# A change to a kernel

A Trainium2 kernel in Tile. Each change is traced through the code before it is run; then its result is given, and at the end why.

## The inputs

From the reference program:

~~~python
D_MODEL = 1024
BATCH = 1
SEQ = 1024
DEPTH = 1
DEC_BATCH = 8
DEC_SEQ = 4
PAST_LEN = 8192
PAGE_SIZE = 128
A_WIDTH = D_MODEL // 2
A_GROUPS = 4
A_GROUP_DIM = A_WIDTH // A_GROUPS
CHUNK = 128
B_HEADS = 8
HEAD_DIM = 64
B_WIDTH = B_HEADS * HEAD_DIM
KV_HEADS = 2
GQA = B_HEADS // KV_HEADS
BLOCK = 64
N_SELECT = 16
WINDOW = 512
CMP_HIDDEN = HEAD_DIM
N_KV_SLOTS = 6
N_PAGED_SLOTS = 4
QBLOCK = 128
D_FF = ((8 * D_MODEL // 3) + 127) // 128 * 128
CONV_W = 3
EPS = 1e-6
NEG = -1e30
FORCE_SCORE = 1e4
PAD_POS = -(2 ** 30)
KV_COLS = N_KV_SLOTS * KV_HEADS * HEAD_DIM
IN_COLS = 2 * A_WIDTH + B_WIDTH + KV_COLS + 3 * B_HEADS + 2 * D_MODEL
SPLIT_IDX = (2 * A_WIDTH, 2 * A_WIDTH + B_WIDTH, 2 * A_WIDTH + B_WIDTH + KV_COLS,
             2 * A_WIDTH + B_WIDTH + KV_COLS + 3 * B_HEADS)
kernel_name = "hybrid_gmlp_nsa_convffn_adaln_step"
~~~

The reference program's inputs, by name, type and shape:

~~~text
x_prompt: float32 [1, 1024, 1024]
x_sample: float32 [8, 4, 1024]
cache_kv: float32 [1, 640, 128, 4, 2, 64]
state_kv_win: float32 [1, 8, 512, 2, 2, 64]
state_ffn_conv: float32 [1, 8, 2, 5632]
page_table: int32 [8, 64]
c_prompt: float32 [1, 1024]
c_sample: float32 [8, 1024]
w_ada: float32 [1, 1024, 6144]
b_ada: float32 [1, 6144]
g_norm1: float32 [1, 1024]
w_in: float32 [1, 1024, 4376]
ln_v_g: float32 [1, 512]
ln_v_b: float32 [1, 512]
w_spatial: float32 [1, 4, 128, 128]
b_spatial: float32 [1, 4, 128]
cmp_pe: float32 [1, 2, 64, 64]
cmp_w1: float32 [1, 2, 64, 64, 64]
cmp_b1: float32 [1, 2, 64]
cmp_w2: float32 [1, 2, 64, 64]
cmp_b2: float32 [1, 2, 64]
w_branch_a: float32 [1, 512, 1024]
w_branch_b: float32 [1, 512, 1024]
w_out: float32 [1, 1024, 1024]
g_norm2: float32 [1, 1024]
w_up: float32 [1, 1024, 5632]
w_conv: float32 [1, 3, 5632]
b_conv: float32 [1, 5632]
w_down: float32 [1, 2816, 1024]
g_final: float32 [1024]
~~~

## The kernel

This version passes the check below. Parts that the changes do not touch are left out, as marked.

~~~python
from contextlib import ExitStack
import concourse.bass as bass
import concourse.tile as tile
from concourse import mybir
F32 = mybir.dt.float32
F32R = mybir.dt.float32r
BF = mybir.dt.bfloat16
I32 = mybir.dt.int32
AF = mybir.ActivationFunctionType
OP = mybir.AluOpType
AX = mybir.AxisListType
PSUM = bass.MemoryType.PSUM
R = 1056
NP = 1024
CH = ((0, 384), (384, 768), (768, 1056))
HR, HB = 528, 264
EPS = 1e-6
NEG = -1e30
AHEAD = 2
S2, S3 = 4, 2
EARLY = 8
TILES = (4, 5, 1, 6, 0, 7, 2, 3)
YP = (0, 1, 3, 5, 7), (2, 5)
VD = (0, 2, 4, 6, 8)
SCALE = {1: "dppd", 2: "ppddppdd"}
THIRD = (0, 1)
class TP:
    count = 0
    def __init__(self, pool):
        self.pool = pool
    def __call__(self, shape, dt=F32, tag=None, bufs=None):
        TP.count += 1
        kw = {"name": f"t{TP.count}"}
        if tag is not None:
            kw["tag"] = tag
            kw["bufs"] = bufs
        return self.pool.tile(shape, dt, **kw)
    def release(self):
        self.pool.release()
def step_kernel(tc, A):
    nc = tc.nc
    sync, act, dve, pool, pe = nc.sync, nc.scalar, nc.vector, nc.gpsimd, nc.tensor
    def mm(out, lhsT, rhs, start, stop):
        return pe.matmul(out, lhsT, rhs, start=start, stop=stop)
    def behind(ins):
        queue = ExitStack()
        for i in ins:
            queue.enter_context(tc.issue_after(i.ins))
        return queue
    def new_pool(name, side=None):
        kw = {} if side is None else {"side": side}
        return TP(tc.alloc_tile_pool(name=name, bufs=1, reuse_waits="tile", **kw))
    dram = TP(tc.alloc_tile_pool(name="dram", bufs=1, space=bass.MemoryType.DRAM))
    def psum_pool(n):
        return TP(tc.alloc_tile_pool(name=f"psum{n}", bufs=1, reuse_waits="tile", space=PSUM))
    psum = psum_pool(0)
    def pA():
        return psum([128, 512], F32, "A", 4)
    def pT():
        return psum([128, 512], F32, "T", 2)
    def pU():
        return psum([128, 512], F32, "U", 2)
    def pD():
        return psum([128, 2, 512], F32, "D", 2)
    def pM():
        return psum([128, 512], F32, "M", 4)
    C = new_pool("consts")
    C2 = new_pool("consts2", "right")
    S = new_pool("slots")
    NS = 24
    def slot(dt=F32):
        return S([128, R], dt, "S", NS)
# ... lines 73 to 106 left out
    def part(shift, mask):
        a = tmpi([128, 1], I32)
        dve.tensor_scalar(a, pi, shift, mask, op0=OP.logical_shift_right, op1=OP.bitwise_and)
        f = tmpi([128, 1])
        dve.tensor_copy(f, a)
        return f
    def col(shift, mask, n=128):
        a = tmpi([128, n], I32)
        dve.tensor_scalar(a, ci[:, 0:n], shift, mask, op0=OP.logical_shift_right, op1=OP.bitwise_and)
        f = tmpi([128, n])
        dve.tensor_copy(f, a)
        return f
# ... lines 119 to 158 left out
    W = new_pool("weights", "right")
    wq, RAWS = sync, 4
    R1 = new_pool("r1", "right")
    R0 = new_pool("r0")
    hblk = R1([32, 2, 64])
    pool.memset(hblk, 1.0)
    pool.affine_select(out=hblk, in_=hblk, pattern=[[-16, 2], [0, 64]], compare_op=OP.is_ge,
                       fill=0.0, base=0, channel_multiplier=1)
    pool.affine_select(out=hblk, in_=hblk, pattern=[[16, 2], [0, 64]], compare_op=OP.is_ge,
                       fill=0.0, base=15, channel_multiplier=-1)
    cT = R0([128, 8, 9])
    sync.dma_start(cT, A["cT"])
    X = R0([128, 8, R])
    xs = [X[:, k] for k in range(8)]
    def x_load(c):
        a, b = CH[c]
        for k in (0, 4):
            sync.dma_start(X[:, k:k + 4, a:b], A["xT"][k:k + 4, :, a:b].rearrange("k p r -> p k r"))
    x_load(0)
    bada = C2([128, 48])
    act.dma_start(bada, A["b_ada"])
# ... lines 180 to 182 left out
    dve.memset(sc, 0.0)
    th = R0([128, 8, 9])
    act.activation(th, cT, AF.Tanh, scale=0.5)
    dve.tensor_scalar(th, th, 0.5, 0.5, op0=OP.mult, op1=OP.add)
    dve.tensor_tensor(sc[:, :, 0:9], th, cT, op=OP.mult)
    mod = C([128, 48, 9])
    WP = 524
    def ada_load(ch, raw, per, queue):
        tiles = []
        for p0 in range(0, 8, per):
            t = raw()
            queue.dma_start(t, A["w_ada"][ch][:, p0 * 512:(p0 + per) * 512])
            tiles.append(t)
        return tiles
    def ada_chunk(ch, tiles, per, own, bank, bank2):
        ps = bank()
        for h in range(2):
            for g in range(4):
                k = 4 * h + g
                mm(ps[32 * g:32 * g + 32], sc[:, k], tiles[k // per][:, (k % per) * 512:(k % per + 1) * 512],
                   h == 0, h == 1)
        modev = own()
        yield act.copy(modev, ps)
        pt = bank2()
        v = pt[:, 0:64].rearrange("p (f c) -> p f c", c=16)
        for f in range(4):
            mm(v[:, f, 0:9], modev[:, f * 128:(f + 1) * 128], rep[:, 0:9], True, True)
        dve.tensor_tensor(mod[:, ch * 4:ch * 4 + 4], v[:, :, 0:9],
                          bada[:, ch * 4:ch * 4 + 4, None].to_broadcast([128, 4, 9]), op=OP.add)
    def mod_scale(which, norm, f=0, n=8):
        m = C([128, n, 9])
        dve.tensor_scalar(m, mod[:, which * 8 + f:which * 8 + f + n], 1.0, None, op0=OP.add)
        dve.tensor_tensor(m, m, g123[:, norm, f:f + n, None].to_broadcast([128, n, 9]), op=OP.mult)
        return m
    def row_sums(pv, ts):
        w = ts[0].shape[1]
        for i in range(-(-w // 128)):
            n = min(128, w - 128 * i)
            for k, t in enumerate(ts):
                m = mm(pv[0:n, i:i + 1], t[:, 128 * i:128 * i + n], ones, k == 0, k == len(ts) - 1)
        return m
    def rstd_rows(acc, a, b, pv=None):
        w = b - a
        m1 = None
        if pv is None:
            pv = pT()
            m1 = row_sums(pv, [acc])
        nt = -(-w // 128)
        v = C([128, 4], F32, "rs", 3)
        dve.memset(v, 1.0)
        full = w // 128
        dve.tensor_scalar(v[:, 0:full], pv[:, 0:full], 1.0 / 1024, EPS, op0=OP.mult, op1=OP.add)
        if full < nt:
            n = w - 128 * full
            dve.tensor_scalar(v[0:n, full:nt], pv[0:n, full:nt], 1.0 / 1024, EPS, op0=OP.mult, op1=OP.add)
        y = newton_rsqrt(v, 4)
        pr = pU()
        for i in range(nt):
            n = min(128, w - 128 * i)
            m2 = pe.transpose(pr[:, 128 * i:128 * i + n], y[0:n, i:i + 1].to_broadcast([n, 128]), ident[0:n, 0:n])
        return pr[:, 0:w], m1, m2
    def newton_rsqrt(v, n):
        y = C([128, n], F32, f"rs_y{n}", 3)
        t = C([128, n], F32, f"rs_t{n}", 3)
        act.activation(t, v, AF.Sqrt)
        dve.reciprocal(y, t)
        dve.tensor_tensor(t, y, y, op=OP.mult)
        dve.tensor_tensor(t, t, v, op=OP.mult)
        dve.tensor_scalar(t, t, -0.5, 1.5, op0=OP.mult, op1=OP.add)
        dve.tensor_tensor(y, y, t, op=OP.mult)
        return y
    def modulate(t, f, scale, shift, a, b, eng=dve):
        e = min(b, NP) - a
        act.activation(t[:, 0:e], t[:, 0:e], AF.Identity, scale=scale[:, f, 0:1], bias=shift[:, f, 0:1])
        if b > NP:
            ts = t[:, e:b - a].rearrange("p (b t) -> p b t", t=4)
            eng.tensor_tensor(ts, ts, scale[:, f, 1:9, None].to_broadcast([128, 8, 4]), op=OP.mult)
            eng.tensor_tensor(ts, ts, shift[:, f, 1:9, None].to_broadcast([128, 8, 4]), op=OP.add)
    def split(t, hi, lo):
        act.copy(hi, t)
        dve.tensor_tensor(lo, t, hi.bitcast(F32), op=OP.subtract)
    RB = R0([128, R])
    def x_stats(c):
        a, b = CH[c]
        sq = [R0([128, 384], F32, "sq", 8)[:, 0:b - a] for k in range(8)]
        for k in range(8):
            act.activation(sq[k], xs[k][:, a:b], AF.Square)
            if k:
                dve.tensor_tensor(sq[0], sq[0], sq[k], op=OP.add)
        pv = pT()
        row_sums(pv, sq[0:1])
        act.copy(RB[:, a:b], rstd_rows(None, a, b, pv)[0])
    def x_mult(c):
        a, b = CH[c]
        for k in range(8):
            (pool if k % 3 == 2 else dve).tensor_tensor(xs[k][:, a:b], xs[k][:, a:b], RB[:, a:b], op=OP.mult)
    def wload(src, n):
        raw = W([128, WP], F32, "raw", RAWS)[:, 0:n]
        wq.dma_start(raw, src)
        hi = W([128, WP], F32R, "hi", 4)[:, 0:n]
        lo = W([128, WP], F32R, "lo", 4)[:, 0:n]
        split(raw, hi, lo)
        return hi, lo
    def rows_weights(ch):
        return [wload(A["w_rows"][ch][:, p0 * 262:(p0 + 2) * 262], 524) for p0 in range(0, 8, 2)]
    half = lambda: slot()[:, 0:1024]
    early = {ch: ada_load(ch, half, 2, sync) for ch in (0, 2, 1, 3)}
    wr = rows_weights(2)
    x_load(1)
    x_load(2)
    x_stats(0)
    x_mult(0)
    for ch in (0, 2, 1, 3):
        for _ in ada_chunk(ch, early[ch], 2, lambda: slot()[:, 0:512], pU, pT):
            pass
    ptab = C2([8, 64], I32)
    act.dma_start(ptab, A["pt"])
    dve.tensor_scalar(ptab, ptab, 0, 639, op0=OP.max, op1=OP.min)
    w1s = [slot() for _ in range(4)]
    for i in range(4):
        sync.dma_start(w1s[i][:, 0:1024], A["w1"][:, i * 8:(i + 1) * 8].rearrange("p d c -> p (d c)"))
    pec = R1([128, 32, 2])
    act.dma_start(pec, A["pe"])
    w2 = C2([128, 2, 64])
    dve.memset(w2, 0.0)
    for s in range(2):
        act.dma_start(w2[64 * s:64 * s + 64, s], A["w2"][64 * s:64 * s + 64])
    b1 = C2([128, 1])
    act.dma_start(b1, A["b1"])
    b2k = C2([128, 1])
    for h in range(2):
        act.dma_start(b2k[64 * h:64 * h + 64], A["b2"][0:64])
    b2v = C2([128, 2, 64])
    act.dma_start(b2v, bass.AP(tensor=A["b2"].tensor, offset=A["b2"].offset + 64, ap=[[0, 128], [0, 2], [1, 64]]))
    wq = act
    A1 = [mod_scale(1, 0, f, 4) for f in (0, 4)]
    B1 = mod[:, 0:8]
    hh = [slot(F32R) for _ in range(8)]
    hl = [slot(F32R) for _ in range(8)]
    def h_tile(k, a, b):
        t = xs[k][:, a:b]
        e = min(b, NP) - a
        if k % 3 == 1:
            act.activation(t[:, 0:e], t[:, 0:e], AF.Identity, scale=A1[k // 4][:, k % 4, 0:1], bias=B1[:, k, 0:1])
        else:
            dve.tensor_scalar(t[:, 0:e], t[:, 0:e], A1[k // 4][:, k % 4, 0:1], B1[:, k, 0:1], op0=OP.mult, op1=OP.add)
        if b > NP:
            ts = t[:, e:b - a].rearrange("p (b t) -> p b t", t=4)
            dve.tensor_tensor(ts, ts, A1[k // 4][:, k % 4, 1:9, None].to_broadcast([128, 8, 4]), op=OP.mult)
            dve.tensor_tensor(ts, ts, B1[:, k, 1:9, None].to_broadcast([128, 8, 4]), op=OP.add)
        hi = act.copy(hh[k][:, a:b], t)
        return hi, (pool if k % 3 == 2 else dve).tensor_tensor(hl[k][:, a:b], t, hh[k][:, a:b].bitcast(F32),
                                                                 op=OP.subtract)
    def weights_t(src, K):
        hi, lo = [], []
        for p0 in range(0, K, 4):
            n = min(4, K - p0)
            a, b = wload(src[:, p0 * 128:(p0 + n) * 128], n * 128)
            for i in range(n):
                hi.append(a[:, i * 128:(i + 1) * 128])
                lo.append(b[:, i * 128:(i + 1) * 128])
        return hi, lo
    def products(w, xh, xl, a, b, evac, behind=(), bank=pA):
        ps = bank()[:, 0:b - a]
        K = len(xh)
        for k in reversed(range(K)):
            with ExitStack() as queue:
                for step, ins in behind:
                    if K - 1 - k >= step:
                        queue.enter_context(tc.issue_after(ins.ins))
                mm(ps, w[0][k], xh[k][:, a:b], k == K - 1, False)
                mm(ps, w[0][k], xl[k][:, a:b], False, False)
                mm(ps, w[1][k], xh[k][:, a:b], False, k == 0)
        evac(a, b, ps)
    def dense(src, K, xh, xl, evac, load_weights=weights_t):
        w = load_weights(src, K)
        for a, b in CH:
            products(w, xh, xl, a, b, evac)
    def after(t):
        dve.tensor_copy(t[0:1, 0:1], G[0:1, 6, 12:13])
        return t
    G = C2([128, 9, 24])
    vs_new = C2([128, 256])
    dve.memset(vs_new, 0.0)
    def rows(ch, steps=[(tt, k) for tt in range(9) for k in range(8)]):
        hi, lo = [], []
        for a, b in wr:
            for i in range(2):
                hi.append(a[:, i * 262:(i + 1) * 262])
                lo.append(b[:, i * 262:(i + 1) * 262])
        banks = {}
        for tt, k in steps:
            n = 128 if tt < 8 else 32
            c0 = tt * 128
            x0 = min(c0, R - 128)
            if k == 0:
                banks[tt] = pA()[:, 0:262]
            ps = banks[tt]
            mm(ps, hh[k][:, x0:x0 + 128], hi[k], k == 0, False)
            mm(ps, hh[k][:, x0:x0 + 128], lo[k], False, False)
            mm(ps, hl[k][:, x0:x0 + 128], hi[k], False, k == 7)
            if k < 7:
                continue
            ps = ps[c0 - x0:128]
            dve.tensor_copy(G[0:n, tt, 6 * ch:6 * ch + 6], ps[:, 256:262])
            if ch < 2:
                if ch == 0 and tt in VD:
                    dve.tensor_copy(vn[tt][:, ch * 256:(ch + 1) * 256], ps[:, 0:256])
                else:
                    act.copy(vn[tt][:, ch * 256:(ch + 1) * 256], ps[:, 0:256])
                if ch == 1:
                    act.activation(vn[tt], vn[tt], AF.Gelu_apprx_tanh)
                continue
            rk = R1([128, 256], F32, "rk", 3)[0:n]
            act.copy(rk, ps[:, 0:256])
            pool.dma_start(A["o_rows"][ch - 2][c0:c0 + n], rk)
            if ch == 3:
                if tt == 8:
                    dve.tensor_copy(vs_new[0:32], rk)
                continue
            if tt < 8:
                v = rk.rearrange("p (s h e d) -> p s h e d", s=2, h=2, e=2)
                for be in range(2):
                    for dh in range(2):
                        (dve if dh else pool).tensor_copy(
                            xb[64 * dh:64 * dh + 64, :, :, 2 * tt + be, :].rearrange("p d s h -> p s h d"),
                            v[64 * be:64 * be + 64, :, :, dh, :])
    LATE = 9
    KC, VC = slot(), slot()
    kc_of = lambda b: KC[:, b * 128:(b + 1) * 128]
    vc_of = lambda b: VC[:, b * 128:(b + 1) * 128]
    def w1(d, s):
        return w1s[d // 8][:, (d % 8) * 128 + 64 * s:(d % 8) * 128 + 64 * s + 64]
    b1t = C2([128, 1])
    pages, starts, freed = ([], []), [], {}
    def load_pages(items, after=None, share=(1, 4, 6), depth=2):
        for n in range(0, len(items), 4):
            i = items[n][2]
            own = len(starts) % 8 in share
            queue, kind = (act, mybir.EngineType.Activation) if own else (sync, mybir.EngineType.SP)
            before = pages[own]
            def load():
                return nc.values_load_multi_w_load_instructions(
                    ptab[i // 64:i // 64 + 1, i % 64:i % 64 + 4], engines=[kind],
                    min_val=0, max_val=639, skip_runtime_bounds_check_because="the table was clamped on chip")[1]
            with ExitStack() as order:
                if len(before) >= depth:
                    order.enter_context(tc.issue_after(before[-depth].ins))
                if own and after is not None:
                    order.enter_context(tc.issue_after(after.ins))
                rs = load()
            for (dst, src, _), r in zip(items[n:n + 4], rs):
                d = queue.dma_start(dst, src[bass.ds(r, 1)].rearrange("g p c -> p (g c)"))
            before.append(d)
# ... lines 437 to 439 left out
    def compress_load(n):
        b, half = n // 2, n % 2
        home = "b" if n >= LATE and n % 2 else "a"
        st = (R2B if home == "b" else PG)([128, 32, 256], F32, "st", 1)
        load_pages([(st[:, i], A["pcmp"], b * 64 + half * 32 + i) for i in range(32)], freed.get(home),
                   () if n == 5 else (1, 4, 6))
        paged[n] = st, home
    def compress(n):
        if n not in paged:
            compress_load(n)
        st, home = paged.pop(n)
        ps = pU()
        for d in range(32):
            for s in range(2):
                m = mm(ps[64 * s:64 * s + 64, 0:128], w1(d, s),
                       st[:, :, s * 128 + 4 * d:s * 128 + 4 * d + 4], d == 0, d == 31)
            if d == 0 and hidden:
                compress_end(m)
        return n, ps, home
    def compress_act(n, ps, home):
        g = PG([128, 2, 64], F32, "g", 1)
        freed[home] = act.activation(g.rearrange("p h n -> p n h"), ps[:, 0:128].rearrange("p (n h) -> p n h", h=2),
                                     AF.Gelu_apprx_tanh, bias=b1t)
        hidden.append((n, g))
    def compress_end(m=None):
        n, g = hidden.pop()
        b, half = n // 2, n % 2
        q0 = 64 * half
        pt = (pT if n >= 14 else pU)()
        with behind([m] if m else []):
            for h in range(2):
                mm(pt[64 * h:64 * h + 64, 0:64], w2[:, 0], g[:, h], True, True)
            for h in range(2):
                mm(pt[q0:q0 + 64, 64 + 64 * h:128 + 64 * h], g[:, h], w2[:, 1], True, True)
        with tc.high_priority() if n >= 14 else ExitStack():
            dve.tensor_scalar(kc_of(b)[:, 64 * half:64 * half + 64], pt[:, 0:64], b2k, None, op0=OP.add)
            dve.tensor_tensor(vc_of(b)[q0:q0 + 64], pt[q0:q0 + 64, 64:192],
                              b2v[q0:q0 + 64].rearrange("p h d -> p (h d)"), op=OP.add)
    last = []
    xc = R1([128, 32, 2, 33])
    xb = xc[:, :, :, 0:32].rearrange("p d s (n h) -> p d s n h", h=2)
    pool.tensor_copy(xc[:, :, :, 32], pec)
    for c in range(3):
        with behind(last):
            for k in range(8):
                last = h_tile(k, *CH[c])
        if c < 2:
            x_stats(c + 1)
            x_mult(c + 1)
        rows(2, [(tt, k) for h in (range(4), range(4, 8)) for tt in range(3 * c, 3 * c + 3) for k in h])
    R0.release()
    PG = new_pool("pages")
    with behind(last):
        wr = rows_weights(3)
    rows(3)
    wr = rows_weights(0)
    first = compress(0)
    kcb = C2([128, 2, 16])
    dve.memset(kcb, 0.0)
    vcb = C2([128, 4, 128])
    dve.memset(vcb, 0.0)
    ps = pU()
    for d in range(32):
        for s in range(2):
            mm(ps[64 * s:64 * s + 64, 0:33], w1(d, s), xc[:, d, s], d == 0, d == 31)
    dve.tensor_tensor(b1t, ps[:, 32:33], b1, op=OP.add)
    gp = R1([128, 32])
    act.activation(gp.rearrange("p (h n) -> p n h", h=2), ps[:, 0:32].rearrange("p (n h) -> p n h", h=2),
                   AF.Gelu_apprx_tanh, bias=b1t)
    pt = pT()
    for h in range(2):
        mm(pt[64 * h:64 * h + 64, 0:16], w2[0:64, 0], gp[0:64, 16 * h:16 * h + 16], True, True)
    for h in range(2):
        dve.tensor_scalar(kcb[64 * h:64 * h + 64, h], pt[64 * h:64 * h + 64, 0:16],
                          b2k[64 * h:64 * h + 64], None, op0=OP.add)
    pt = pT()
    mm(pt[0:32, 0:64], gp[64:128], w2[64:128, 1], True, True)
    vt = R1([32, 64])
    dve.tensor_tensor(vt, pt[0:32, 0:64], b2v[0:32, 0], op=OP.add)
    for j in range(4):
        dve.tensor_tensor(vcb[32 * j:32 * j + 32, j].rearrange("p (h d) -> p h d", h=2),
                          vt[:, None, :].to_broadcast([32, 2, 64]), hblk, op=OP.mult)
    compress_act(*first)
    R1.release()
    RV = new_pool("rv", "right")
    RV2 = new_pool("rv2", "right")
    vn = [RV([128, 512]) for _ in range(8)] + [RV([32, 512])]
    lng = after(RV2([128, 512], F32, "sg", 2))
    lnb = after(RV2([128, 512], F32, "sg", 2))
    sync.dma_start(lng, bass.AP(tensor=A["ln"].tensor, offset=A["ln"].offset, ap=[[0, 128], [1, 512]]))
    sync.dma_start(lnb, bass.AP(tensor=A["ln"].tensor, offset=A["ln"].offset + 512, ap=[[0, 128], [1, 512]]))
    wspf = after(RV2([128, 512]))
    wsp = wspf.rearrange("p (g t) -> p g t", g=4)
    sync.dma_start(wsp, A["wspT"])
    pool.affine_select(out=wsp, in_=wsp, pattern=[[0, 4], [1, 128]], compare_op=OP.is_ge,
                       fill=0.0, base=0, channel_multiplier=-1)
    bspf = after(RV2([128, 512]))
    bsp = bspf.rearrange("p (g t) -> p g t", g=4)
    sync.dma_start(bsp, bass.AP(tensor=A["b_sp"].tensor, offset=A["b_sp"].offset,
                                ap=[[0, 128], [128, 4], [1, 128]]))
    wsp4 = RV2([32, 4, 4])
    for b in range(8):
        sync.dma_start(wsp4[4 * b:4 * b + 4], A["wspT"][0:4, :, 0:4])
    wsps = RV2([32, 4, 8, 4])
    for g in range(4):
        dve.tensor_tensor(wsps[:, g], wsp4[:, g, None, :].to_broadcast([32, 8, 4]),
                          tri32[0:32].rearrange("p (b t) -> p b t", t=4), op=OP.mult)
    rows(0)
    wr = rows_weights(1)
    compress_act(*compress(1))
    rows(1)
    compress_act(*compress(2))
    mv = RV2([128, 9, 2])
    dve.memset(mv, 1.0)
    for tt in range(9):
        n = 128 if tt < 8 else 32
        st = RV2([128, 6], F32, "bn", 2)[0:n]
        dve.bn_stats(st, vn[tt])
        dve.bn_aggr(mv[0:n, tt], st)
    vv = C2([128, 9])
    dve.tensor_scalar(vv, mv[:, :, 1], EPS, None, op0=OP.add)
    y = newton_rsqrt(vv, 9)
    for tt in range(9):
        n = 128 if tt < 8 else 32
        dve.tensor_scalar(vn[tt], vn[tt], mv[0:n, tt, 0:1], y[0:n, tt:tt + 1],
                          op0=OP.subtract, op1=OP.mult)
        dve.tensor_tensor(vn[tt], vn[tt], lng[0:n], op=OP.mult)
        dve.tensor_tensor(vn[tt], vn[tt], lnb[0:n], op=OP.add)
    sync.dma_start(A["o_vch"], vn[8])
    act.activation(G[:, 0:8], G[:, 0:8], AF.Tanh, scale=0.5)
    act.activation(G[0:32, 8], G[0:32, 8], AF.Tanh, scale=0.5)
    dve.tensor_scalar(G[:, 0:8], G[:, 0:8], 0.5, 0.5, op0=OP.mult, op1=OP.add)
    dve.tensor_scalar(G[0:32, 8], G[0:32, 8], 0.5, 0.5, op0=OP.mult, op1=OP.add)
    sig_d = dram([16, 128, R])
    stored = []
    def merge_gate(j, sg):
        dense(A["w_t"][10 + j], 8, hh, hl,
              lambda a, b, ps, sg=sg: act.activation(sg[:, a:b], ps, AF.Tanh, scale=0.5))
        dve.tensor_scalar(sg, sg, 0.5, 0.5, op0=OP.mult, op1=OP.add)
        stored.append(pool.dma_start(sig_d[j], sg))
        return sg
    ya_d = dram([4, 128, R])
    for j in range(4):
        u = slot()
        dense(A["w_t"][j], 8, hh, hl,
              lambda a, b, ps, u=u: act.activation(u[:, a:b], ps, AF.Gelu_apprx_tanh))
        for s in range(3):
# ... lines 587 to 589 left out
            if s < 2:
                for i in range(4):
                    mm(ps[:, 128 * i:128 * i + 128], vn[4 * s + i][:, 128 * j:128 * j + 128], wsp[:, j], True, True)
                dve.tensor_tensor(tmp.rearrange("p (i t) -> p i t", t=128),
                                  ps.rearrange("p (i t) -> p i t", t=128),
                                  bsp[:, j, None, :].to_broadcast([128, 4, 128]), op=OP.add)
            else:
                mm(ps[:, 0:32], vn[8][:, 128 * j:128 * j + 128], wsps[:, j].rearrange("p b t -> p (b t)"), True, True)
                dve.tensor_tensor(tmp[:, 0:32].rearrange("p (b t) -> p b t", t=4),
                                  ps[:, 0:32].rearrange("p (b t) -> p b t", t=4),
                                  bsp[:, j, None, 0:4].to_broadcast([128, 8, 4]), op=OP.add)
            uc = u[:, 512 * s:512 * s + w]
            pool.tensor_tensor(uc, uc, tmp[:, 0:w], op=OP.mult)
        sync.dma_start(ya_d[j], u)
        if j % 2:
            compress_act(*compress(3 + j // 2))
# ... lines 606 to 608 left out
    QB = C2([128, 8, 2, 4, 4])
    dve.memset(QB, 0.0)
    k_new = C2([128, 2, 32])
    def query(j):
        q = slot()
        dense(A["w_t"][4 + j], 8, hh, hl,
              lambda a, b, ps, t=q: act.mul(t[:, a:b], ps, 0.125))
        for h in range(2):
            dve.tensor_copy(QB[64 * h:64 * h + 64, :, h, :, j],
                            q[64 * h:64 * h + 64, NP:R].rearrange("p (b t) -> p b t", t=4))
        pool.dma_start(q_d[j], q)
    kr_of = []
    def key(j):
        kr = slot()
        kr_of.append(kr)
        dense(A["w_t"][8 + j], 8, hh, hl, lambda a, b, ps, t=kr: act.copy(t[:, a:b], ps))
        dve.tensor_copy(k_new[:, j], kr[:, NP:R])
        pool.dma_start(A["o_k"][j], kr)
        if j == 1:
            for b in range(8):
                pool.dma_start(A["o_wsk"][b][:, 508:512], kr[:, NP + 4 * b:NP + 4 * b + 4])
    GR = C2([128, 2, 3])
    GS = C2([128, 8])
    MB = C2([128, 8, 32])
    YCW = C2([128, 2, 128])
    def small(w, tag, bufs):
        return C2([128, w], F32, tag, bufs)
    def blocks(gr, bank):
# ... lines 637 to 639 left out
        dve.tensor_tensor(gt, pt[:, 0:24].rearrange("p (b h) -> p b h", h=8),
                          head01[:, None, :].to_broadcast([128, 3, 8]), op=OP.mult)
        dve.tensor_reduce(GR[:, gr], gt, axis=AX.X, op=OP.add)
        g4 = small(4, "pg", 1)
# ... lines 644 to 651 left out
        su = small(1, "ps", 3)
        act.activation(p, ps[:, 0:128], AF.Exp, bias=nm, accum_out=su)
        r = small(1, "ps", 3)
        dve.tensor_scalar(r, su, 1e-30, None, op0=OP.max)
# ... lines 656 to 663 left out
        MA = small(128, "pa", 3)
# ... lines 665 to 677 left out
        pct = small(128, "pa", 3)
        act.copy(pct, pt[:, 0:128])
        yield 6
        pt = bank()
# ... lines 682 to 715 left out
    KX = new_pool("kx", "right")
    R3 = new_pool("r3", "right")
    KH, KL = [], []
    def key_tiles(j):
        k0, k1 = slot(F32R), slot(F32R)
        l0, l1 = slot(F32R), KX([128, NP], F32R) if j else slot(F32R)
        f = kr_of[j][:, 0:NP]
        for h, k, l in ((0, k0, l0), (1, k1, l1)):
            own, other = slice(64 * h, 64 * h + 64), slice(64 - 64 * h, 128 - 64 * h)
            act.copy(k[own, 0:NP], f[own])
            act.copy(k[other, 0:NP], f[own])
            dve.tensor_tensor(l[own, 0:NP], f[own], k[own, 0:NP].bitcast(F32), op=OP.subtract)
            dve.tensor_copy(l[other, 0:NP], l[own, 0:NP].bitcast(F32))
        KH.append((k0, k1))
        KL.append((l0, l1))
    def queries(i, l):
        c0 = 128 * i
        qs = slot(F32R)
        dve.tensor_copy(qs[0:1, 0:1], l[0:1, 0:1].bitcast(F32))
        for j in range(4):
            q = qt[j][:, c0:c0 + 128]
            for h in range(2):
                own, other = slice(64 * h, 64 * h + 64), slice(64 - 64 * h, 128 - 64 * h)
                c = (4 * h + j) * 128
                act.copy(qs[own, c:c + 128], q[own])
                dve.tensor_tensor(qs[other, c:c + 128], q[own], qs[own, c:c + 128].bitcast(F32), op=OP.subtract)
        return qs
    key_tiles(0)
    key_tiles(1)
    qt = [slot() for _ in range(4)]
    for j in range(4):
        sync.dma_start(qt[j], q_d[j])
    VV = [slot(), slot()]
    for i in range(2):
        sync.dma_start(VV[i][:, 0:1024].rearrange("p (k c) -> p k c", c=256),
                       A["o_rows"][1][512 * i:512 * i + 512].rearrange("(k p) c -> p k c", p=128))
    compress_act(*compress(14))
# ... lines 753 to 761 left out
    def page_buffer():
        n = len(uses)
        uses.append(None)
        assert n < 4 or uses[n - 4] is not None
        return n, R3S([128, 4, 4, 256], F32, f"st{n % 4}", 1), uses[n - 4] if n >= 4 else None
    YS = R3([128, 8, 32])
    near = {}
    def near_scores(gr):
        use, st, _ = page_buffer()
        st = st.rearrange("p a b c -> p (a b c)")
        wk = st[:, 0:2048].rearrange("p (b n) -> p b n", b=4)
        wv = st[:, 2048:4096].rearrange("p (b k c) -> p b k c", b=4, c=128)
        sync.dma_start(wk, A["wk"][4 * gr:4 * gr + 4].rearrange("b p n -> p b n"))
        for i in range(4):
            sync.dma_start(wv[:, i], A["wv"][4 * gr + i].rearrange("(k p) c -> p k c", p=128))
        ps = pM()
        for i in range(4):
# ... lines 779 to 789 left out
        su = R3([128, 1], F32, "sm1", 8)
        act.activation(s, s, AF.Exp, bias=nm, accum_out=su)
        dve.reciprocal(su, su)
        dve.tensor_scalar(s, s, su, GR[:, gr, 2:3], op0=OP.mult, op1=OP.mult)
        near[gr] = use, wv, s
    def near_turn(gr):
        use, wv, s = near[gr]
        pst = R3([128, 640], F32, "pst", 2)
        pt = pM()
        for k in range(4):
            pe.transpose(pt[:, 128 * k:128 * k + 128], s[:, 128 * k:128 * k + 128], ident)
        act.copy(pst[:, 0:512], pt)
        pt = pM()
        pe.transpose(pt[0:32, 0:128], s[:, 512:544], ident)
        pool.memset(pst[:, 512:640], 0.0)
        dve.tensor_copy(pst[0:32, 512:640], pt[0:32, 0:128])
        near[gr] = use, wv, pst
# ... lines 807 to 827 left out
        use, st, after = page_buffer()
# ... lines 829 to 846 left out
    def sel_turn(n, s):
        pst = R3([128, 640], F32, "pst", 2)
        pt = pM()
        for k in range(4):
            pe.transpose(pt[:, 128 * k:128 * k + 128], s[:, 128 * k:128 * k + 128], ident)
        dve.tensor_copy(pst[:, 0:512], pt)
        if n % 4 == 0:
            pt = pM()
            pe.transpose(pt[0:32, 0:128], s[:, 512:544], ident)
            pool.memset(pst[:, 512:544], 0.0)
            dve.tensor_copy(pst[0:32, 512:544], pt[0:32, 0:32])
        return pst
    def sel_values(n, use, st, pst):
        b, u = n // 4, n % 4
        po = pM()
        for k in range(4):
            for c in range(4):
                mm(po[32 * c:32 * c + 32, 0:128], pst[:, 128 * k + 32 * c:128 * k + 32 * c + 32],
                   st[:, c, k, 128:256], k == 0, k == 3 and not (u == 0 and c == 0))
        if u == 0:
            mm(po[0:32, 0:128], pst[:, 512:544], vs_new[:, 0:128], False, True)
        o = R3([128, 128], F32, "ou", 7)
        uses[use] = act.copy(o, po[:, 0:128])
        sel_state[b][2].append(o)
# ... lines 871 to 902 left out
    def ada_late():
        ch = next(ada_next)
        use, st, _ = page_buffer()
        st = st.rearrange("p a b c -> p (a b c)")
        for p0 in (0, 2048):
            sync.dma_start(st[:, p0:p0 + 2048], A["w_ada"][ch][:, p0:p0 + 2048])
        part = ada_chunk(ch, [st], 8, lambda: R3([128, 544], F32, "su", 2)[:, 0:512], pM, pM)
        uses[use] = next(part)
        return part
    def v_of(kt, branch, h):
        c0 = (kt % 4) * 256 + branch * 128 + 64 * h
        return VV[kt // 4][:, c0:c0 + 64]
# ... lines 915 to 945 left out
    def span_of(i, branch):
        first = max(0, i - 4) if branch else 0
        return first, i + 1 - first
    def scores(n, branch, heads):
# ... lines 950 to 954 left out
        L = 128 * nk
# ... lines 956 to 969 left out
        P = slot()
# ... lines 971 to 982 left out
    def attend(n):
        if n >= len(units):
            return []
        i, _ = units[n]
        state[n] = R3([128, 2, 2], F32, "m4", 4), R3([128, 2, 2], F32, "s4a", 4), {}
        return [lambda b=b, hs=hs: scores(n, b, hs) for b in range(2) for hs in (((0,), (1,)) if i >= 4 else ((0, 1),))]
# ... lines 989 to 991 left out
        i, _ = units[n]
        probs = state[n][2]
        def group(parts):
            pt = pM()
            c = 0
            for branch, h, k, w in parts:
                for b in range(k, k + w):
                    pe.transpose(pt[:, c:c + 128], probs[branch, h][:, 128 * b:128 * b + 128], ident)
                    c += 128
            c = 0
            for branch, h, k, w in parts:
                (act.copy if w > 2 else dve.tensor_copy)(probs[branch, h][:, 128 * k:128 * (k + w)], pt[:, c:c + 128 * w])
                c += 128 * w
# ... lines 1005 to 1020 left out
    def norm(n):
        i, j = units[n]
        s4 = state[n][1]
        dve.reciprocal(s4, s4)
        dve.tensor_tensor(s4, s4, G[:, i, 8:24].rearrange("p (b h g) -> p b h g", b=2, h=2)[:, :, :, j], op=OP.mult)
        f = R3([128, 256], F32, "f4", 1)
        pool.tensor_copy(f.rearrange("p (b h d) -> p b h d", b=2, h=2), s4[:, :, :, None].to_broadcast([128, 2, 2, 64]))
        state[n] += f,
    def values(n):
        i, j = units[n]
        _, _, probs, f = state.pop(n)
# ... lines 1032 to 1047 left out
    pending = []
    def later(steps, wait):
        pending.append([wait, steps])
    def one_more():
        for p in list(pending):
            p[0] -= 1
            if p[0] <= 0:
                wait = next(p[1], None)
                if wait is None:
                    pending.remove(p)
                else:
                    p[0] = wait
    held, turned = {}, {}
# ... lines 1061 to 1070 left out
            def turning():
                turned[m] = sel_turn(m, held[m][2])
                yield from ()
# ... lines 1074 to 1078 left out
    def ya_load():
        for i in (0, 2):
            use, st, _ = page_buffer()
            st = st.rearrange("p a b c -> p (a b c)")[:, 0:2 * R].rearrange("p (j r) -> p j r", r=R)
            sync.dma_start(st, ya_d[i:i + 2].rearrange("j p r -> p j r"))
            ya.extend([st[:, 0], st[:, 1]])
            uses[use] = ()
        use, st, _ = page_buffer()
        st = st.rearrange("p a b c -> p (a b c)").rearrange("p (m c) -> p m c", c=512)
        sync.dma_start(st, A["w_ba"].rearrange("m p c -> p m c"))
        return st
    def ya_split(j):
        a, l = slot(F32R), slot(F32R)
        split(ya[j], a, l)
        ah.append(a)
        al.append(l)
    def near_turning(gr):
        near_turn(gr)
        yield from ()
# ... lines 1098 to 1120 left out
        at = {rounds * q // len(mine): k for q, k in enumerate(mine)}
# ... lines 1122 to 1182 left out
    W = new_pool("weights3", "right")
    def raw_load(src, late=lambda t: t):
        t = late(W([128, 512], F32, "raw", 6))[:, 0:src.shape[1]]
        sync.dma_start(t, src)
        return t
    def weights(src, K, late=lambda t: t):
        w = [], []
        for k in range(0, K, 4):
            hi, lo = parts(raw_load(src[:, 128 * k:128 * min(k + 4, K)], late))
            w[0].extend(hi)
            w[1].extend(lo)
        return w
    def parts(x):
        n = x.shape[1]
        hi, lo = (W([128, 512], F32R, tag, 4)[:, 0:n] for tag in ("hi", "lo"))
        split(x, hi, lo)
        return [[t[:, c:c + 128] for c in range(0, n, 128)] for t in (hi, lo)]
# ... lines 1200 to 1213 left out
        def evac(a, b, ps, t=t, m=m):
            ins = dve.tensor_tensor(t[:, a:b], t[:, a:b], ps, op=OP.mult)
            pool.tensor_tensor(t[:, a:b], ma[m][:, a:b], t[:, a:b], op=OP.add)
            late.append(lambda: split(t[:, a:b], mh[m][:, a:b], ml[m][:, a:b]))
            if len(late) > 1:
                with tc.issue_after(ins.ins):
                    late.pop(0)()
# ... lines 1221 to 1223 left out
    def residual(x, f, gate, a, b, ps, base):
        e = min(b, NP)
        dve.scalar_tensor_tensor(x[:, a:e], ps[:, 0:e - a], gate[:, f, 0:1], base[:, a:e], op0=OP.mult, op1=OP.add)
        if b > NP:
            t = C([128, 8, 4], F32, "rt", 2)
            dve.tensor_tensor(t, ps[:, NP - a:R - a].rearrange("p (b t) -> p b t", t=4),
                              gate[:, f, 1:9, None].to_broadcast([128, 8, 4]), op=OP.mult)
            dve.tensor_tensor(x[:, NP:R].rearrange("p (b t) -> p b t", t=4),
                              base[:, NP:R].rearrange("p (b t) -> p b t", t=4), t, op=OP.add)
    def squares(acc, x, a, b, eng=dve):
        if acc is None:
            acc = N2([128, 384], F32, "acc", 2)[:, 0:b - a]
            act.activation(acc, x, AF.Square)
            return acc
        sq = N2([128, 384], F32, "sq", 2)[:, 0:b - a]
        act.activation(sq, x, AF.Square)
        eng.tensor_tensor(acc, acc, sq, op=OP.add)
        return acc
# ... lines 1242 to 1249 left out
    BS = [slot(F32R) for _ in range(8)]
    def h2_tile(k, rb, a, b, eng=dve):
        t = hr[k][:, a:b]
        dve.tensor_tensor(t, x1[k][:, a:b], rb, op=OP.mult)
        modulate(t, k, A2, B2, a, b, eng)
        e = min(b, HR)
        if e > a:
            split(hr[k][:, a:e], BS[k][:, a:e], BS[k][:, HR + a:HR + e])
# ... lines 1258 to 1276 left out
    RU = 1074
# ... lines 1278 to 1281 left out
    copied = []
    def half_products(w, x, banks, behind=()):
        steps = list(behind)
        for c in range(2):
# ... lines 1286 to 1295 left out
    def up_tile():
        up = R5B([128, RU], F32, "up", 3)
        pool.memset(up[:, 0:2], 0.0)
        return up
    def sample_of(t):
        return t[:, 1026:RU].rearrange("p (b t) -> p b t", t=6)[:, :, 2:6]
    def pieces(up, half):
        if half == 0:
            return [(up[:, 2 + HB * c:2 + HB * c + HB], c, 0, HB) for c in range(2)]
        return [(up[:, 2 + HR:2 + HR + HB], 0, 0, HB), (up[:, 2 + HR + HB:2 + NP], 1, 0, NP - HR - HB),
                (sample_of(up), 1, NP - HR - HB, 32)]
    def by4(t, n):
        return t.rearrange("p (b t) -> p b t", t=4) if n == 32 else t
    def conv(n, up):
        us = up[:, 1026:RU].rearrange("p (b t) -> p b t", t=6)
        copied.append(pool.tensor_copy(cout[:, n, 0:2], up[:, 1024:1026]))
        pool.tensor_copy(cout[:, n, 2:18].rearrange("p (b t) -> p b t", t=2), us[:, :, 4:6])
        acc = R5B([128, RU], F32, "acc", 2)
        w = RU - 2
        act.activation(acc[:, 0:w], up[:, 0:w], AF.Identity, scale=cw[:, n, 0:1], bias=cw[:, n, 3:4])
        dve.scalar_tensor_tensor(acc[:, 0:w], up[:, 1:1 + w], cw[:, n, 1:2], acc[:, 0:w], op0=OP.mult, op1=OP.add)
        dve.scalar_tensor_tensor(acc[:, 0:w], up[:, 2:2 + w], cw[:, n, 2:3], acc[:, 0:w], op0=OP.mult, op1=OP.add)
        return acc
    def first_products(j, behind=()):
        t = slot()
        for i, bank in enumerate((pA, pU)):
            X = [bank(), bank()]
            half_products([w[4 * i:4 * i + 4] for w in early[j]], BS[4 * i:4 * i + 4], X, behind[i:i + 1] if i == 0 else behind[1:])
            for c in range(2):
                act.copy(t[:, HR * i + HB * c:HR * i + HB * c + HB], X[c][:, 0:HB])
        return t
# ... lines 1327 to 1333 left out
        def add_up():
            eng = pool if j else dve
            eng.tensor_tensor(s1, a21, a22, op=OP.add)
            eng.tensor_tensor(s2, s1, a11, op=OP.subtract)
            eng.tensor_tensor(s3, a11, a21, op=OP.subtract)
            eng.tensor_tensor(s4, a12, s2, op=OP.subtract)
# ... lines 1340 to 1342 left out
    def pair(j, cst, raws, sums, add_up, begun=None):
        (a11, a12, a22), (s1, s2, s3, s4) = raws, sums
        ua = up_tile()
        if begun is None:
            w11 = parts(a11)
            X = [pA(), pA()]
# ... lines 1349 to 1360 left out
        def product(w, x, bank):
            X = [bank(), bank()]
            half_products(w, x, X)
            return X
        def add(up, half, banks, other=None):
            for o, c, c0, n in pieces(up, half):
                dve.tensor_tensor(o, by4(banks[c][:, c0:c0 + n], n), other(c, c0, n) if other else o, op=OP.add)
        def of_p1(c, c0, n):
            return by4(p1[:, HB * c + c0:HB * c + c0 + n], n)
        def of_ua(c, c0, n):
            return sample_of(ua) if n == 32 else ua[:, 2 + HR + HB * c + c0:2 + HR + HB * c + c0 + n]
# ... lines 1372 to 1377 left out
        Y = product(parts(a22), T4, pA)
# ... lines 1379 to 1382 left out
        if j:
            Y = product(parts(s1), T1, pT)
# ... lines 1385 to 1399 left out
    def windows(n):
        with tc.issue_after(copied[-1].ins):
            pool.dma_start(A["o_wsk"][n][:, 0:508], A["wk"][n][:, 4:512])
            pool.dma_start(A["o_wsv"][n][0:508], A["wv"][n][4:512])
# ... lines 1404 to 1406 left out
    def turned(x, t):
        act.copy(t[:, 0:HR], x)
        dve.tensor_tensor(t[:, HR:R], x, t[:, 0:HR].bitcast(F32), op=OP.subtract)
        return t
    def sums_of(k):
        h2_tile(k, *done)
        h2_tile(4 + k, *done)
        f = slot()
        F.append((f[:, 0:HR], f[:, HR:R]))
        dve.tensor_tensor(F[k][0], b2(4 + k), b2(k), op=OP.subtract)
        dve.tensor_tensor(F[k][1], F[k][0], b1(k), op=OP.add)
        turned(F[k][1], T2[k])
# ... lines 1419 to 1447 left out
    def late(t):
        if not ff[0]:
            dve.tensor_copy(t[0:1, 0:1], end.bitcast(F32)[0:1, 0:1])
        return t
    done = None
    ff = [[], [], []]
    def ff_pair(c):
        (a, b), k0 = CH[c], len(ff[c])
        w = b - a
        for k in (k0, k0 + 1):
            home = (0 if k < 6 else 1, 2 if k < 6 else 0 if k < 16 else 1, 0 if k < 6 else 1 if k < 16 else 2)[c]
            t = R6([128, 768], F32R, "ff", 16) if home == 1 else R6B([128, 768], F32R, "ff", 6) if home else slot(F32R)
            hi, lo = t[:, 0:w], t[:, 384:384 + w]
            sync.dma_start(lo.bitcast(F32), ff_d[k][:, a:b])
            split(lo.bitcast(F32), hi, lo)
            ff[c].append((hi, lo))
    def down_weights(m, k0, n):
        wd[m].extend(zip(*weights(A["w_down"][m][:, 128 * k0:128 * (k0 + n)], n, late)))
    def down(m, f, ps, k0, k1, behind=()):
        for k in range(k0, k1):
            with ExitStack() as queue:
                for step, ins in behind:
                    if k >= step:
                        queue.enter_context(tc.issue_after(ins.ins))
                mm(ps, wd[m][k][0], f[k][0], k == 0, False)
                mm(ps, wd[m][k][0], f[k][1], False, False)
                mm(ps, wd[m][k][1], f[k][0], False, k == 21)
    def y_tile(m, rb, a, b):
        if m in YP[a == CH[2][0]]:
            pool.tensor_tensor(x1[m][:, a:b], x1[m][:, a:b], rb, op=OP.mult)
        else:
            dve.scalar_tensor_tensor(x1[m][:, a:b], x1[m][:, a:b], g123[:, 2, m:m + 1], rb, op0=OP.mult, op1=OP.mult)
        (act if m % 2 and a == CH[2][0] else sync).dma_start(A["o_y"][m][:, a:b], x1[m][:, a:b])
# ... lines 1481 to 1554 left out
def layouts(np, i):
# ... lines 1556 to 1566 left out
    def stat(a):
        K, M = a.shape
        return a.reshape(K // 128, 128, M // 128, 128).transpose(2, 1, 0, 3).reshape(M // 128, 128, K)
    f["w_t"] = stat(wt)
    rows = []
# ... lines 1572 to 1600 left out
_OUTS = {
# ... lines 1602 to 1604 left out
def kernel(**inputs):
# ... lines 1606 to 1611 left out
    for k, a in arrays.items():
        args[k] = nc.dram_tensor(k, a.shape, mybir.dt.from_np(a.dtype), kind="ExternalInput").ap()
    for k, s in _OUTS.items():
        args[k] = nc.dram_tensor(k, s, F32, kind="ExternalOutput").ap()
# ... lines 1616 to 1619 left out
    rows, kt = r["o_rows"], r["o_k"]
# ... lines 1621 to 1631 left out
~~~

## The check

Each version is built for the chip and then run in the instruction-level simulator with its race detector on. The run must end, and the outputs must be finite and agree with the reference within bounds. A version can fail by a data race, a semaphore race, a deadlock, NaN or inf, wrong values, a read of memory that it has not written, or a refusal by the build. The simulator fills memory that was never written with NaN and refuses most reads of bytes that still belong to an earlier tile. Tile gives a tile its slot at its first write; tiles of one tag take their slots in the order in which the code first writes them, while other ready work may be reordered; a deadlock over slots is found when the kernel is built. The race detector takes semaphore waits and drains, with what follows from them, as order. Queue order serves between TensorE's matmuls and transposes, except in the row-tile case below; on another engine it does not order a compute instruction's write after an earlier compute instruction's read, whatever the distance. It also counts as data races, when nothing orders them, two engines on one PSUM bank and 32-partition quadrant, reads included; two matmuls from different row tiles of one tiling mode into one bank and quadrant; and two Pool instructions in which different Q7 cores both read or both write the same 16 partitions, the cores being counted from each operand's start partition. A wait on an engine's compute instruction covers its earlier compute instructions. Most reads of SBUF or PSUM bytes last written under another tensor's name are refused, padding included.

## Change 1, to the kernel above

~~~diff
--- before.py
+++ after.py
@@ -264,13 +264,15 @@
     RB = R0([128, R])
     def x_stats(c):
         a, b = CH[c]
-        sq = [R0([128, 384], F32, "sq", 8)[:, 0:b - a] for k in range(8)]
+        sq = []
         for k in range(8):
+            sq.append(R0([128, 384], F32, "sq", 5)[:, 0:b - a])
             act.activation(sq[k], xs[k][:, a:b], AF.Square)
-            if k:
-                dve.tensor_tensor(sq[0], sq[0], sq[k], op=OP.add)
+            if k not in (0, 5):
+                t = sq[0 if k < 5 else 5]
+                (dve if k < 5 else pool).tensor_tensor(t, t, sq[k], op=OP.add)
         pv = pT()
-        row_sums(pv, sq[0:1])
+        row_sums(pv, [sq[0], sq[5]])
         act.copy(RB[:, a:b], rstd_rows(None, a, b, pv)[0])
     def x_mult(c):
         a, b = CH[c]
@@ -289,9 +291,13 @@
     early = {ch: ada_load(ch, half, 2, sync) for ch in (0, 2, 1, 3)}
     wr = rows_weights(2)
     x_load(1)
-    x_load(2)
     x_stats(0)
     x_mult(0)
+    pairs = [slot(F32R) for _ in range(4)]
+    raws = [slot() for _ in range(2)]
+    for p in range(2):
+        sync.dma_start(raws[p][:, 0:1048], A["w_rows"][3][:, 1048 * p:1048 * p + 1048])
+    x_load(2)
     for ch in (0, 2, 1, 3):
         for _ in ada_chunk(ch, early[ch], 2, lambda: slot()[:, 0:512], pU, pT):
             pass
@@ -322,6 +328,20 @@
     def h_tile(k, a, b):
         t = xs[k][:, a:b]
         e = min(b, NP) - a
+        if a:
+            A0, B0 = A1[k // 4][:, k % 4, 0:1], B1[:, k, 0:1]
+            dve.scalar_tensor_tensor(t[:, 0:e], t[:, 0:e], A0, RB[:, a:a + e], op0=OP.mult, op1=OP.mult)
+            hi, lo = hh[k][:, a:b], hl[k][:, a:b]
+            act.activation(hi[:, 0:e], t[:, 0:e], AF.Identity, bias=B0)
+            if b > NP:
+                ts, rs = (x.rearrange("p (b t) -> p b t", t=4) for x in (t[:, e:b - a], RB[:, NP:R]))
+                pool.tensor_tensor(ts, ts, rs, op=OP.mult)
+                pool.tensor_tensor(ts, ts, A1[k // 4][:, k % 4, 1:9, None].to_broadcast([128, 8, 4]), op=OP.mult)
+                pool.tensor_tensor(ts, ts, B1[:, k, 1:9, None].to_broadcast([128, 8, 4]), op=OP.add)
+                pool.tensor_copy(hi[:, e:b - a], t[:, e:b - a])
+                pool.tensor_tensor(lo[:, e:b - a], t[:, e:b - a], hi[:, e:b - a].bitcast(F32), op=OP.subtract)
+            return dve.scalar_tensor_tensor(lo[:, 0:e], t[:, 0:e], B0, hi[:, 0:e].bitcast(F32),
+                                            op0=OP.add, op1=OP.subtract)
         if k % 3 == 1:
             act.activation(t[:, 0:e], t[:, 0:e], AF.Identity, scale=A1[k // 4][:, k % 4, 0:1], bias=B1[:, k, 0:1])
         else:
@@ -330,9 +350,9 @@
             ts = t[:, e:b - a].rearrange("p (b t) -> p b t", t=4)
             dve.tensor_tensor(ts, ts, A1[k // 4][:, k % 4, 1:9, None].to_broadcast([128, 8, 4]), op=OP.mult)
             dve.tensor_tensor(ts, ts, B1[:, k, 1:9, None].to_broadcast([128, 8, 4]), op=OP.add)
-        hi = act.copy(hh[k][:, a:b], t)
-        return hi, (pool if k % 3 == 2 else dve).tensor_tensor(hl[k][:, a:b], t, hh[k][:, a:b].bitcast(F32),
-                                                                 op=OP.subtract)
+        act.copy(hh[k][:, a:b], t)
+        return (pool if k % 3 == 2 else dve).tensor_tensor(hl[k][:, a:b], t, hh[k][:, a:b].bitcast(F32),
+                                                           op=OP.subtract)
     def weights_t(src, K):
         hi, lo = [], []
         for p0 in range(0, K, 4):
@@ -364,7 +384,7 @@
     G = C2([128, 9, 24])
     vs_new = C2([128, 256])
     dve.memset(vs_new, 0.0)
-    def rows(ch, steps=[(tt, k) for tt in range(9) for k in range(8)]):
+    def rows(ch, wr, steps=[(tt, k) for tt in range(9) for k in range(8)]):
         hi, lo = [], []
         for a, b in wr:
             for i in range(2):
@@ -475,24 +495,24 @@
             dve.tensor_scalar(kc_of(b)[:, 64 * half:64 * half + 64], pt[:, 0:64], b2k, None, op0=OP.add)
             dve.tensor_tensor(vc_of(b)[q0:q0 + 64], pt[q0:q0 + 64, 64:192],
                               b2v[q0:q0 + 64].rearrange("p h d -> p (h d)"), op=OP.add)
-    last = []
     xc = R1([128, 32, 2, 33])
     xb = xc[:, :, :, 0:32].rearrange("p d s (n h) -> p d s n h", h=2)
     pool.tensor_copy(xc[:, :, :, 32], pec)
     for c in range(3):
-        with behind(last):
-            for k in range(8):
-                last = h_tile(k, *CH[c])
-        if c < 2:
-            x_stats(c + 1)
-            x_mult(c + 1)
-        rows(2, [(tt, k) for h in (range(4), range(4, 8)) for tt in range(3 * c, 3 * c + 3) for k in h])
+        for k in range(8):
+            last = h_tile(k, *CH[c])
+        with behind([] if c else [last]):
+            if c == 0:
+                for p, t in enumerate(pairs):
+                    split(raws[p // 2][:, p % 2 * 524:p % 2 * 524 + 524], t[:, 0:524], t[:, 524:1048])
+            if c < 2:
+                x_stats(c + 1)
+        for ch, w in ((2, wr), (3, [(t[:, 0:524], t[:, 524:1048]) for t in pairs])):
+            rows(ch, w, [(tt, k) for h in (range(4), range(4, 8)) for tt in range(3 * c, 3 * c + 3) for k in h])
     R0.release()
     PG = new_pool("pages")
-    with behind(last):
-        wr = rows_weights(3)
-    rows(3)
-    wr = rows_weights(0)
+    with behind([last]):
+        wr = rows_weights(0)
     first = compress(0)
     kcb = C2([128, 2, 16])
     dve.memset(kcb, 0.0)
@@ -544,10 +564,10 @@
     for g in range(4):
         dve.tensor_tensor(wsps[:, g], wsp4[:, g, None, :].to_broadcast([32, 8, 4]),
                           tri32[0:32].rearrange("p (b t) -> p b t", t=4), op=OP.mult)
-    rows(0)
+    rows(0, wr)
     wr = rows_weights(1)
     compress_act(*compress(1))
-    rows(1)
+    rows(1, wr)
     compress_act(*compress(2))
     mv = RV2([128, 9, 2])
     dve.memset(mv, 1.0)
~~~

### Trace

1. Hunks in order.
 - `x_stats`: tag "sq" of R0 drops from 8 slots to 5. Two running sums appear, `sq[0]` on dve and `sq[5]` on pool, and `row_sums` takes both.
 - Prologue: `x_load(2)` moves later. New `pairs` (4 F32R slots) and `raws` (2 slots) come from tag "S" of pool S, with two DMAs from `w_rows[3]`.
 - `h_tile`: a new branch for `a > 0` folds `RB` into the modulation. The return value is now one instruction.
 - `rows` takes `wr` as an argument.
 - Main loop: splits of `raws` into `pairs` at c == 0, `x_mult(c + 1)` is dropped, and `rows` runs for ch 2 and 3 in each c.
 - `rows_weights(0)` replaces `rows_weights(3)` after PG, and `rows(0, wr)` and `rows(1, wr)` follow.

2. `x_stats`, five slots. k = 0..4 write sq[0]..sq[4] into five slots. sq[1]'s last reader is the add at k = 1, `tensor_tensor(t, t, sq[k])`, so its slot comes free. Could sq[5] be forced onto sq[0]'s slot, which `row_sums` holds to the end? Slots are not handed out in strict rotation. In tag "S", `w1s` lives until `compress(15)` while `u`, `q` and `kr` keep taking slots, and a fixed rotation would bring one of them onto a `w1s` slot. So sq[5] takes the slot of sq[1], sq[6] that of sq[2] and sq[7] that of sq[3]. At most five are live. This closes on the adds at k = 1, 2, 3.

3. Sums in `x_stats`. k = 1..4 go to sq[0] and k = 6, 7 go to sq[5], so all eight squares are covered. `row_sums` starts at k == 0 and stops at k == 1 for each column i, and both operands have width b - a. The values equal the old sum apart from rounding. Pool reads and writes SBUF only, so its operands are legal.

4. `raws` DMA bounds. `A["w_rows"][3]` holds 8 * 262 = 2096 columns. p = 0 reads 0..1048 and p = 1 reads 1048..2096. A slot holds R = 1056 floats, so 1048 fit. The split reads `raws[p // 2][:, p % 2 * 524 : ... + 524]`: p = 3 reads raws[1] columns 524..1048, all written. In `pairs`, hi is 0:524 and lo 524:1048, which matches `(t[:, 0:524], t[:, 524:1048])`.

5. `h_tile` with a = 384 (c = 1): e = 384, and t becomes x * A * RB. ACT writes hi = t + B0 rounded to F32R, and lo = (t + B0) - hi. For c = 2, a = 768, b = 1056 and e = 256. The tail is 32 columns, and `rs = RB[:, 1024:1056]` has the matching (8, 4) shape. Tail: t * RB * A1 + B1, a copy to hi, then the subtraction. Does anything still need the dropped `x_mult`? c = 0 keeps `x_mult(0)`, and c = 1, 2 multiply by RB here. RB[:, a:b] is written by `x_stats(c + 1)` one iteration earlier. The values agree, and Tile puts the waits on these tiles.

6. Callers of `h_tile` and `rows`. `last` is one instruction, and `behind([last])` and `behind([] if c else [last])` iterate lists. All uses of `rows` pass weights. The names close.

7. Slots of tag "S", with `NS = 24`. Tile assigns a slot at the first write, in code order. `pairs` is named early but written late. First writes in order:
 - `early`: 16 halves
 - `raws[0]`, `raws[1]`: DMAs before the ada chunks, total 18
 - `modev`: 4 tiles in the four `ada_chunk` calls, total 22
 - `w1s`: 4 tiles
 - `hh[k]`, `hl[k]`: 16 tiles, all written in `h_tile` at c = 0
 - `pairs[0]` to `pairs[3]`: in the split loop after the eight `h_tile` calls

8. Do the early ones get out of the way? The `early` tiles are last read by the matmuls of `ada_chunk`, and the `modev` tiles by the `rep` matmuls. Neither depends on the later tiles, so these 20 slots come back. After that, live are raws 2, w1s 4, hh 8 and hl 8 = 22.

9. Can any of these 22 end before `pairs` is written? `w1s` is read by `w1(d, s)` in `compress(0)`, in the `xc` matmuls, and on to `compress(15)`, all after the loop. `hh` and `hl` are read by `rows` and later by `dense(..., hh, hl, ...)`. `raws` are read only by the splits. So 20 stay, and the two raws end only through the splits.

10. The split loop by hand, with 24 slots.
 - p = 0: `act.copy(hi, t)` writes pairs[0] first: 23 live.
 - p = 1: pairs[1]: 24 live. After both parts of its split, raws[0] has no reader left, giving 23.
 - p = 2: pairs[2] takes that slot: 24 live (20 + pairs 3 + raws[1]).
 - p = 3: `act.copy` into `pairs[3]` needs a slot, and 20 + 3 + 1 = 24 are taken.
 
 The only tile close to its end is raws[1], whose reader is this same split: `raws[3 // 2][:, 524:1048]`.

11. Could another of the 24 be released without pairs[3]? pairs[0..2] are read by `rows(3, ...)` at c = 0, 1 and 2, whose matmuls for k = 6, 7 need pairs[3]; their last reads come at c = 2, and need PSUM banks of tag "A" that the unfinished tiles of c = 0 and 1 hold. hh and hl wait for the later dense products, and w1s for `compress(15)`. A release of raws[1] needs the split of pairs[3], which needs a slot. The circle is closed: 25 tiles are needed at once in 24 slots.

12. Does the peak of the older code agree with this count? 20 long-lived plus KC, VC = 22, plus up to two of `u`, `q` or `kr`, which is 24. KC and VC are first written in `compress_end`, after the main loop, so they do not count here. NS = 24 is consistent with the older peak. Step 10's figure stands.

13. Could reordering rescue it, with pairs written before some `hh`? Tiles of one tag are first written in code order, and all sixteen hh/hl writes precede the splits in the code. Lines 73 to 106 and other omitted parts could only add users of tag "S"; they cannot raise the printed `NS = 24`.

14. Remaining places. The R0 pool shrinks by three "sq" tiles. `wr` from `rows_weights(2)` keeps the four "hi"/"lo" slots until rows(2) at c = 2, and `rows_weights(0)` follows afterwards, so the weight tags turn over. PSUM tag "A" of four banks: up to three tt are open per group, since (tt, k) runs over three tt per half, and they end at k == 7 before ch 3 opens more. This closes.

15. The fault is met on every schedule: the first write of `pairs[3]` waits for a slot that only its own reading of `raws[1]` would free. It should be found when the kernel is built, as a deadlock over slots, before any value is computed. The arithmetic of the other hunks looks sound.

Verdict before the run: it deadlocks (chance of passing: 5 in 100).

### Result

The version deadlocked.

~~~text
DeadlockException: Deadlock detected!
Tile t107_378 (needed by I-537, InstTensorCopy from kernel.py::262) is waiting for a slot of tag 'S' of pool 'slots' (bufs=24); all of that tag's slots are held by t104_375, t105_376, t106_377, t109_380, t123_456, t124_457, t125_458, t126_459, t134_483, t135_484, t136_485, t137_486, t138_487, t139_488, t140_489, t141_490, t142_491, t143_492, t144_493, t145_494, t146_495, t147_496, t148_497, t149_498.
Tile t264_1844 (needed by I-1845, InstDMACopy from kernel.py::283) is waiting for a slot of tag 'raw' of pool 'weights' (bufs=4); all of that tag's slots are held by t218_1277, t221_1283, t224_1289, t227_1295.
Tile t219_1279 (needed by I-1281, InstTensorCopy from kernel.py::262) is waiting for a slot of tag 'hi' of pool 'weights' (bufs=4); all of that tag's slots are held by t80_298, t83_304, t86_310, t89_316.
Tile t195_853 (needed by I-854, InstMatmult from kernel.py::44) is waiting for a slot of tag 'A' of pool 'psum0' (bufs=4); all of that tag's slots are held by t175_683, t176_696, t177_709, t194_840.
Tile t3189_23568 (needed by I-23569, InstMemset from kernel.py::232) is waiting for a slot of tag 'rs' of pool 'consts' (bufs=3); all of that tag's slots are held by t1935_15574, t2004_15960, t2081_16370.
Tile t289_2299 (needed by I-2309, InstDMACopy from kernel.py::455) is waiting for a slot of tag 'st' of pool 'pages' (bufs=1); all of that tag's slots are held by t276_1868.
If the tiles on a line above must be live at the same time, raise bufs= for their tag or give some of them another tag.
  line 1636, in kernel: with tile.TileContext(nc, schedule_with_timeline_sim=True) as tc:
~~~

## Trying a fix

Steps 7 to 11 already found this fault. `t107_378` in the message's first line is `pairs[3]`; the 24 holders are three `pairs`, `t109_380` as `raws[1]`, four `w1s` and sixteen `hh`/`hl`. The repair can let the final split begin without a separate raw slot.

~~~diff
--- before.py
+++ after.py
@@ -295,7 +295,6 @@
     x_mult(0)
     pairs = [slot(F32R) for _ in range(4)]
-    raws = [slot() for _ in range(2)]
-    for p in range(2):
-        sync.dma_start(raws[p][:, 0:1048], A["w_rows"][3][:, 1048 * p:1048 * p + 1048])
+    for p, t in enumerate(pairs):
+        sync.dma_start(t[:, 524:1048].bitcast(F32), A["w_rows"][3][:, 524 * p:524 * p + 524])
     x_load(2)
     for ch in (0, 2, 1, 3):
@@ -504,6 +503,6 @@
         with behind([] if c else [last]):
             if c == 0:
-                for p, t in enumerate(pairs):
-                    split(raws[p // 2][:, p % 2 * 524:p % 2 * 524 + 524], t[:, 0:524], t[:, 524:1048])
+                for t in pairs:
+                    split(t[:, 524:1048].bitcast(F32), t[:, 0:524], t[:, 524:1048])
             if c < 2:
                 x_stats(c + 1)
~~~

Each raw quarter lands in the low half of its own pair and is split in place, as `ff_pair` does. Sixteen `early`, four `pairs` and four `modev` tiles fill 24 slots; the first and last groups end without later tiles. Then `pairs`, `w1s`, `hh` and `hl` again make 24, and `KC`/`VC` wait for the pairs to end. That leaves no spare slot, and the new `h_tile` branch has not yet run, so a hidden race remains possible. Chance of passing: 77 in 100.

The patched version was refused by the build.

~~~text
DOES NOT COMPILE: [INTERNAL_ERROR] [NCC_INLA001] Unhandled exception with message: === BIR verification failed ===
Reason: Instruction output is consumed by FP32r matmult I-684 but is not rounded to FP32r
Instruction: I-379
Opcode: DMACopy
Instruction Source: (DMACopy: I-379)Source Kernel "kernel:"File "kernel.py",line 298
Output index: 0
Argument AP:
Access Pattern: [[1056,128],[1,524]]
Offset: 524
Memory Location: {t104_375}@SB<0,54208>(128x4224)#Internal DebugInfo: <t104_375||[128, 1056]>
[cut]
~~~

### A second try, on top of the first

The first cause stands: its deadlock is gone, but the patch fell short. The build names DMA `I-379`, 524 columns at offset 524 of `t104_375`, which is `pairs[0]`; matmul `I-684` is said to consume it unrounded as FP32r. The patched line `sync.dma_start(t[:, 524:1048].bitcast(F32), ...)` put raw float32 where `rows(3)` takes `lo`. The later in-place subtraction did not satisfy this check; the message is cut. Raw data therefore needs memory that no FP32r matmul reads, yet tag "S" has no slot left. Pool W's F32 tag "raw" fits: four tiles of `WP = 524` columns, one for each quarter. Its earlier users, from `rows_weights(2)`, end at splits that need no "S" slot; those from `rows_weights(0)` come later.

~~~diff
--- before.py
+++ after.py
@@ -295,6 +295,7 @@
     x_mult(0)
     pairs = [slot(F32R) for _ in range(4)]
-    for p, t in enumerate(pairs):
-        sync.dma_start(t[:, 524:1048].bitcast(F32), A["w_rows"][3][:, 524 * p:524 * p + 524])
+    raws = [W([128, WP], F32, "raw", RAWS) for _ in range(4)]
+    for p, t in enumerate(raws):
+        sync.dma_start(t, A["w_rows"][3][:, 524 * p:524 * p + 524])
     x_load(2)
     for ch in (0, 2, 1, 3):
@@ -503,6 +504,6 @@
         with behind([] if c else [last]):
             if c == 0:
-                for t in pairs:
-                    split(t[:, 524:1048].bitcast(F32), t[:, 0:524], t[:, 524:1048])
+                for t, raw in zip(pairs, raws):
+                    split(raw, t[:, 0:524], t[:, 524:1048])
             if c < 2:
                 x_stats(c + 1)
~~~

Both halves of each pair are now written only through `split`, with F32R outputs, and DMA touches only F32 tiles. The "S" peak is twenty long-lived tiles plus four pairs, exactly 24; tag "raw" passes four tiles at a time from `rows_weights(2)` to these loads and then to `rows_weights(0)`, without added space. The simulator has not yet reached the new `h_tile` and `x_stats` code, where a race or wrong value could still show. Chance of passing: 84 in 100.

The patched version passed the check.

The pass confirms that the pairs fit once raw quarters use tag "raw"; it was not run on a chip. This cures the fault. Given up: those loads wait for the splits of `rows_weights(2)`.

"DMA touches only F32 tiles" and "therefore needs memory that no FP32r matmul reads" are too wide: `ff_pair` passes with `sync.dma_start(lo.bitcast(F32), ff_d[k][:, a:b])`. Why that DMA is accepted is not shown. The first try's "without a separate raw slot" holds for tag "S" only: the patch that passed gives each raw quarter a slot of tag "raw". No other printed place needs mending.

## Why change 1 failed

The deciding rule stands under "The check": a tile gets its slot at its first write, in code order within a tag. Before the change, the main loop used neither `pairs` nor `raws`; the weights of `rows(3)` went through pool W, whose raw, high and low tiles have tags of their own, so 20 tiles of tag "S" stayed live there.

The first patch met a second rule, one of the build's verification: here it refused the patch's DMA of unrounded `w_rows` data into bytes that an FP32r matmul consumes, although `split` rewrites those bytes in place before the matmul; `ff_pair`'s DMA from `ff_d` passes. Raw data in a separate F32 tile, with both operand halves written by `split` as F32R, satisfies it.

On a chip. The build stops while the instructions are being ordered, so no program exists and nothing reaches a chip.

The trace in hindsight. The forecast of a deadlock was right, and step 10 decided it: "20 + 3 + 1 = 24 are taken". The list of holders agrees with steps 7 to 11.

Step 12's older peak of two among `u`, `q` and `kr`, and the end of `w1s` at `compress(15)` in step 9, rest partly on left-out lines. The count needs neither, since `w1s` is read after the loop anyway.

The result bears out step 8: no `early` or `modev` tile is among the holders. The patched version also runs with the five "sq" slots of step 2 and with the new `h_tile` branch of step 5, so neither held a fault that this check finds.

To carry over. When new tiles join a shared tag, list the live tiles at each first write rather than at each tile() call, and check whether the last slot can be freed only by the instruction that waits for it, or by one that depends on that instruction.
